# A change to a kernel

A Trainium2 kernel in raw Bass. Each change is traced through the code before it is run; then its result is given, and at the end why.

## The inputs

From the reference program:

~~~python
D_MODEL = 1024
BATCH = 1
SEQ = 256
DEPTH = 1
N_HEADS = 8
HEAD_DIM = 64
ATTN_WIDTH = N_HEADS * HEAD_DIM
ROPE_THETA = 10000.0
MOBA_BLOCK = 256
MOBA_TOPK = 3
Q_CHUNK = 64
SSM_GROUP_SIZE = 16
SSM_GROUPS = 32
SSM_WIDTH = SSM_GROUPS * SSM_GROUP_SIZE
SSM_STATE = 64
DT_MIN = 0.001
DT_MAX = 0.1
IN_WIDTH = SSM_WIDTH + 3 * ATTN_WIDTH + 2 * D_MODEL
N_EXPERTS = 32
TOP_K = 4
D_FF = D_MODEL
SWIGLU_ALPHA = 1.702
SWIGLU_LIMIT = 7.0
MOE_BLOCK = 128
NORM_EPS = 1e-6
NEG_INF = -1e30
DEPTH_2 = 2
NEG_INF_2 = -1e30
TINY = 1e-30
D_FF_2 = 2816
Q_BLOCK = 128
MLA_HEADS = 8
MLA_NOPE = 64
MLA_ROPE = 32
MLA_V = 64
MLA_Q_LORA = 256
MLA_KV_LORA = 128
GLA_HEADS = 4
GLA_DK = 64
GLA_DV = 128
GLA_GATE_RANK = 16
GLA_GATE_TAU = 16.0
GLA_CHUNK = 64
NSA_HEADS = 16
NSA_KV_GROUPS = 4
NSA_HEAD_DIM = 64
NSA_CMP_LEN = 32
NSA_CMP_STRIDE = 16
NSA_CMP_HIDDEN = 128
NSA_SEL_LEN = 64
NSA_TOP_N = 16
NSA_WINDOW = 512
NSA_Q_BLOCK = 64
NSA_FORCE_SCORE = 1e4
HY_IN = sum(HY_SPLITS)
def setup_inputs(seed=0):
    out = dict(first_inputs(seed))
    for name, value in second_inputs(seed + 1).items():
        if name != "x":
            out[name + "_2"] = value
    return out
def setup_inputs(seed=0):
    import zlib
    import numpy as np
    out = dict(_drawn_inputs(seed))
    spreads = {}
    factors = {'ffn_post_g': 3.179,
     'ssm_lam_re': 200.0,
     'b_gate': 8.0,
     'b_up': 8.0,
     'b_down': 8.0,
     'ffn_norm_2': 3.745,
     'mix_norm_2': 3.271,
     'mla_q_norm_2': 8.0,
     'mla_kv_norm_2': 8.0,
     'gla_b_a_2': 3.35,
     'gla_out_norm_2': 7.688,
     'nsa_pos_k_2': 21.42,
     'final_norm_2': 22.846,
     'nsa_pos_v_2': 23.142,
     'ssm_c_re': 4.657}
    for name, (base, spread) in spreads.items():
        noise = np.random.default_rng([zlib.crc32(name.encode()), seed]).standard_normal(out[name].shape)
        drawn = base * np.exp(spread * noise) if base else spread * noise
        out[name] = jnp.asarray(drawn.astype(out[name].dtype))
    for name, factor in factors.items():
        out[name] = (out[name] * factor).astype(out[name].dtype)
    return out
~~~

## The kernel

This version passes the check below. Parts that the changes do not touch are left out, as marked.

~~~python
from contextlib import ExitStack
import numpy as np
import concourse.bass as bass
from concourse import mybir
F32 = mybir.dt.float32
F32R = mybir.dt.float32r
BF16 = mybir.dt.bfloat16
I32 = mybir.dt.int32
ALU = mybir.AluOpType
ACT = mybir.ActivationFunctionType
AX_X = mybir.AxisListType.X
P = 128
S = 256
# ... lines 14 to 18 left out
TINY = 1e-30
E = 32
# ... lines 21 to 44 left out
FFN_POS = {m: p for p, m in enumerate(FFN_DOWNS)}
# ... lines 46 to 89 left out
PARAM_AT, PARAM_W = offsets(PARAMS)
CONST_AT, CONST_W = offsets(CONSTS)
ANGLE_AT, ANGLE_W = offsets([(n, w) for n, _, _, w in ANGLES])
# ... lines 93 to 96 left out
SIGNALS = """small_loaded step_dve step_act step_pool
# ... lines 98 to 101 left out
 heads_T heads_T_act heads_T_dve score_ready negmax exp_done p_norm pT_ready pT_copied o_ready o_copied
# ... lines 103 to 114 left out
ROUTER_PE = {n: i + 1 for i, n in enumerate(["folded 0", "folded 1", "router_ready", "places_ready 1", "places_ready 2", "order_sum", "weights_T", "sorted_sum"])}
ROUTER_DVE = {n: i + 1 for i, n in enumerate(["folded_read 0", "folded_read 1", "chosen", "router_in", "keys_ready", "order_ready", "weights_ready", "flag_ready", "weights_T_done", "sorted_done"])}
class Steps:
    def __init__(self, engine, sem):
        self.engine, self.sem, self.n = engine, sem, 0
    def mark(self, instruction):
        instruction.then_inc(self.sem, 1)
        self.n += 1
        return instruction
    def wait(self, at=None):
        self.engine.wait_ge(self.sem, self.n if at is None else at)
# ... lines 126 to 131 left out
        self.src, self.lo, self.width, self.slot, self.at, self.free, self.sem, self.landed = src, lo, width, slot, at, free, sem, landed
class Batch:
    def __init__(self, q, k, v, out, low=None, first=True, last=True, gate=None, cmp=None):
        self.q, self.k, self.v, self.out, self.low, self.first, self.last, self.gate, self.cmp = q, k, v, out, low, first, last, gate, cmp
        self.n = self.pair = self.first_n = self.first_pair = None
def plan_ring(sig):
# ... lines 138 to 188 left out
    before = list(order)
# ... lines 190 to 230 left out
    for at, j in enumerate(NSA_ORDER):
# ... lines 232 to 238 left out
def par(k, name, a=None, b=None):
    lo, hi = PARAM_AT[name]
    return k["params"][:, lo + (a or 0):(lo + b if b is not None else hi)]
def con(k, name, a=None, b=None):
    lo, hi = CONST_AT[name]
    return k["consts"][:, lo + (a or 0):(lo + b if b is not None else hi)]
def spread(ap, n):
    return ap.unsqueeze(1).to_broadcast([ap.shape[0], n, ap.shape[1]])
def spread_last(ap, n):
    return ap.unsqueeze(2).to_broadcast([ap.shape[0], ap.shape[1], n])
# ... lines 249 to 252 left out
def cond_vector(k, dve):
# ... lines 254 to 256 left out
    k["vs"].mark(dve.tensor_tensor(k["cond"][:, KT:2 * KT], k["cond"][:, 0:KT], k["cond"][:, 2 * KT:3 * KT], ALU.mult))
    k["vs"].mark(dve.memset(k["one_row"][:, :], 1.0))
    k["vs"].mark(dve.memset(k["quarter"][:, :], float(np.float32(TURN * 0.25))))
    for i, value in enumerate((ROUND, -ROUND)):
# ... lines 261 to 265 left out
def ada_tensor(k, pe, j):
# ... lines 267 to 269 left out
    bank = k["ps"][(4, 0, 1)[g]]
    pe.wait_ge(k["landed"][it.slot], it.landed)
    for kk, kt in enumerate(ADA_PARTS[part]):
        for c in range(4):
            at = kk * ADA_GROUP + c * 512
            mm = pe.matmul(bank[32 * c:32 * c + 32, :], k["cond"][:, KT + kt:KT + kt + 1].to_broadcast([P, 32]), k["ring"][it.slot][:, at:at + 512], start=kt == 0, stop=kt == KT - 1)
    mm.then_inc(s["ada_ready"], 1)
def ada_step_tensor(k, pe, i):
# ... lines 278 to 280 left out
    bank = k["ps"][g]
    pe.wait_ge(it.sem, it.landed)
    for c in range(4):
        at = it.at + c * 512
        mm = pe.matmul(bank[32 * c:32 * c + 32, :], k["cond"][:, KT + kt:KT + kt + 1].to_broadcast([P, 32]), k["ring"][it.slot][:, at:at + 512], start=kt == 0, stop=kt == KT - 1)
    mm.then_inc(s["ada_ready"], 1)
def ada_vector(k, dve, g):
    s, vs = k["sig"], k["vs"]
# ... lines 289 to 294 left out
    r, bank = k["ada_r"][:, g, :], k["ps"][(4, 0, 1)[g]]
# ... lines 296 to 300 left out
    if plus:
        lo, hi = plus
        vs.mark(dve.scalar_tensor_tensor(out=r[lo:hi, :], in0=r[lo:hi, :], scalar=1.0, in1=gain[lo:hi, :], op0=ALU.add, op1=ALU.mult))
    if times:
        lo, hi = times
        vs.mark(dve.tensor_tensor(r[lo:hi, :], r[lo:hi, :], gain[lo:hi, :], ALU.mult))
# ... lines 307 to 324 left out
def ada_wide_tensor(k, pe, i):
# ... lines 326 to 330 left out
    sel = con(k, "ident")[:, 32 * c:32 * c + 1].to_broadcast([P, P])
# ... lines 332 to 338 left out
def angles_vector(k, dve):
    s = k["sig"]
    vs = k["vs"]
# ... lines 342 to 344 left out
    for name, col, freq, w in ANGLES:
        lo, hi = ANGLE_AT[name]
        vs.mark(dve.tensor_scalar(ang[:, lo:hi], con(k, freq), k["posf"][:, col:col + 1], None, ALU.mult))
# ... lines 348 to 357 left out
        vs.mark(dve.scalar_tensor_tensor(out=ang, in0=turns, scalar=-part, in1=ang, op0=ALU.mult, op1=ALU.add))
# ... lines 359 to 389 left out
def token_scale_vector(k, dve, i):
# ... lines 391 to 394 left out
    dve.reciprocal(k["ss"][:, 4:6], k["ss"][:, 2:4]).then_inc(s["xn_ready"], 2)
# ... lines 396 to 436 left out
def norm_rows_vector(k, dve, i):
    s = k["sig"]
    vs = k["vs"]
# ... lines 440 to 442 left out
    vs.mark(dve.reciprocal(k["ss"][:, 4:6], k["ss"][:, 2:4]))
# ... lines 444 to 471 left out
        bank = k["ps"][banks[u % len(banks)]][:, 0:d.shape[1]]
# ... lines 473 to 481 left out
def rows_read_scalar(k, act, dsts, j):
    s = k["sig"]
    for t, done in enumerate((s["proj_act"], s["proj_dve"])):
# ... lines 485 to 550 left out
def rope_rotate(eng, steps, dst, src, nh, half, cos, sin, tmp):
# ... lines 552 to 554 left out
    lo, hi = src[:, :, 0:half], src[:, :, half:2 * half]
    steps.mark(eng.tensor_tensor(a, lo, cb, ALU.mult))
    steps.mark(eng.tensor_tensor(b, hi, sb, ALU.mult))
    steps.mark(eng.tensor_tensor(c, hi, cb, ALU.mult))
# ... lines 559 to 563 left out
def angle(k, table, name, p=P):
    lo, hi = ANGLE_AT[name]
    return table[0:p, lo:hi]
def ssm_prep_vector(k, dve):
    s, vs, w = k["sig"], k["vs"], k["ssm_small"]
# ... lines 569 to 591 left out
def ssm_mix_vector(k, dve):
    s, vs, w = k["sig"], k["vs"], k["ssm_small"]
# ... lines 594 to 608 left out
    vs.mark(dve.reciprocal(t3, t2))
# ... lines 610 to 630 left out
    vs = k["vs"]
# ... lines 632 to 659 left out
    s, vs = k["sig"], k["vs"]
# ... lines 661 to 666 left out
        vs.mark(dve.scalar_tensor_tensor(out=a[:, jj, :], in0=time, scalar=ssm_state(k, 6, q * SSM_Q + jj), in1=b[:, jj, :], op0=ALU.mult, op1=ALU.subtract))
    vs.wait()
    for jj in range(SSM_Q):
        vs.mark(dve.scalar_tensor_tensor(out=a[:, jj, :], in0=time, scalar=ssm_state(k, 7, q * SSM_Q + jj), in1=a[:, jj, :], op0=ALU.mult, op1=ALU.add))
# ... lines 671 to 698 left out
    s, vs = k["sig"], k["vs"]
# ... lines 700 to 709 left out
    s, vs = k["sig"], k["vs"]
# ... lines 711 to 719 left out
def ssm_vector(k, dve, tiles):
    s, vs = k["sig"], k["vs"]
    n = SSM_TILES
    C = k["ssm_c"]
    for j in tiles:
        q, jj = divmod(j, SSM_Q)
        A = k["ssm_a"][j % 2]
        decay = k["ssm_small"][:, 3 * n + j:3 * n + j + 1].to_broadcast([P, S])
# ... lines 728 to 751 left out
    lo = PARAM_AT["d_skip"][0]
    dve.scalar_tensor_tensor(out=k["ysT"][:, q, :], in0=k["uT"][:, q, :], scalar=k["params"][:, lo + q:lo + q + 1],
                             in1=k["ps"][6 + q % 2][:, 0:S], op0=ALU.mult, op1=ALU.add).then_inc(s["gelu_in"], 1)
def ssm_tensor(k, pe):
# ... lines 756 to 770 left out
    def outputs(q):
# ... lines 772 to 777 left out
        for n_, (c, trig, part) in enumerate(((0, 0, 0), (1, 1, 1), (2, 0, 1), (2, 1, 0))):
# ... lines 779 to 791 left out
        lo = it.at + (kt % 4) * 512
# ... lines 793 to 839 left out
    k["vs"].mark(dve.tensor_tensor(y, y, k["ssm_sig"][:, b, :], ALU.mult))
    k["vs"].wait()
def rows_turn_tensor(k, pe, jobs):
    s = k["sig"]
    pe.wait_ge(s["rows_dve"], 2)
    pe.wait_ge(s["wide_read"], 2)
    pe.wait_ge(s["ada_rows"], 3)
    for j, pieces in enumerate(jobs):
        if j == 2:
            pe.wait_ge(s["glu_sig"], 2)
        for src, n, col in pieces:
            p = src.shape[0]
            mm = pe.transpose(k["ps"][j][0:n, col:col + p], src, con(k, "ident")[0:p, 0:p])
        mm.then_inc(s["heads_T"], 1)
def turn_read(k, eng, jobs, base, parity):
    s = k["sig"]
    for j, (dst, n, cols, *gain) in enumerate(jobs):
        b = base + j
        if b % 2 != parity:
            continue
        eng.wait_ge(s["heads_T"], b + 1)
        src = k["ps"][b % 4][0:n, 0:cols]
        if parity == 0:
            eng.activation(dst, src, ACT.Copy, scale=gain[0] if gain else 1.0).then_inc(s["heads_T_act"], 1)
        elif gain:
            eng.tensor_scalar(dst, src, gain[0], None, ALU.mult).then_inc(s["heads_T_dve"], 1)
        else:
            eng.tensor_copy(dst, src).then_inc(s["heads_T_dve"], 1)
def turn_one(k, pe, pieces, bank):
    for src, n, col in pieces:
        p = src.shape[0]
        mm = pe.transpose(k["ps"][bank][0:n, col:col + p], src, con(k, "ident")[0:p, 0:p])
    mm.then_inc(k["sig"]["heads_T"], 1)
def turned_copy(k, eng, scalar, job, bank, ready):
    s = k["sig"]
    dst, n, cols, *gain = job
    src = k["ps"][bank][0:n, 0:cols]
    eng.wait_ge(s["heads_T"], ready)
    if scalar:
        eng.activation(dst, src, ACT.Copy, scale=gain[0] if gain else 1.0).then_inc(s["heads_T_act"], 1)
    elif gain:
        eng.tensor_scalar(dst, src, gain[0], None, ALU.mult).then_inc(s["heads_T_dve"], 1)
    else:
        eng.tensor_copy(dst, src).then_inc(s["heads_T_dve"], 1)
def turned(k, eng, total):
    eng.wait_ge(k["sig"]["heads_T_act"], total // 2)
    eng.wait_ge(k["sig"]["heads_T_dve"], total // 2)
def attend_batches(batches, first_batch, first_pair, first_banks):
    pair = first_pair
    for n, u in enumerate(batches):
        u.n, u.pair, u.banks = first_batch + n, pair, 2 * ((first_banks + n) % 3)
        u.first_n, u.first_pair = first_batch, first_pair
        pair += u.last
    return batches
def low_at(pair):
    return pair - HEADS // 2
def out_bank(k, u, single):
    return k["ps"][6] if single else k["ps"][6 + u.pair % 2]
def attend_tensor(k, pe, batches, out_free=None, between=None, after=None, fill=None, single=False):
    s = k["sig"]
    fill = fill or {}
    mask, ident = k["mask_b"][:, 0, :], k["mask_b"][:, 1, :]
    def masks(u, banks):
        ends = [[banks[side][:, lo + keys - P:lo + keys] for side in range(2)] for lo, keys in ((0, P), (P, S))]
        if u.q(0, 0).shape[0] == HD:
            for end in ends:
                for half in range(2):
                    for side in range(2):
                        rows = slice(HD * side, HD * (side + 1))
                        mm = pe.matmul(end[side][:, HD * half:HD * (half + 1)], k["mask_h"][rows, half, :], ident[rows, rows], start=False, stop=True, skip_group_check=True)
        else:
            for end in ends:
                for side in range(2):
                    mm = pe.matmul(end[side], ident, mask, start=False, stop=True, skip_group_check=True)
        return mm
    def score(u):
        if u.n - u.first_n >= 3:
            pe.wait_ge(s["pT_copied"], u.n - 2)
        banks = [k["ps"][u.banks + side] for side in range(2)]
        for lo, keys, t in ((0, P, 0), (P, S, 1)):
            for side in range(2):
                pe.matmul(banks[side][:, lo:lo + keys], u.q(side, t), u.k(side, keys), start=t == 0, stop=False, skip_group_check=True)
        masks(u, banks).then_inc(s["score_ready"], 1)
    def turn(u):
        for t, blocks in enumerate(((0,), (1, 2))):
            pe.wait_ge(s["p_norm"], 2 * u.n + t + 1)
            for side in range(2):
                for b in blocks:
                    mm = pe.transpose(k["ps"][u.banks + side][:, b * P:(b + 1) * P], k["prob"][:, u.n % 2, side, b * P:(b + 1) * P], con(k, "ident"))
        mm.then_inc(s["pT_ready"], 1)
    def weigh(u):
        pe.wait_ge(s["pT_copied"], u.n + 1)
        if single and u.pair - u.first_pair >= 1:
            pe.wait_ge(s["o_copied"], u.pair)
        elif u.first and u.pair - u.first_pair >= 2:
            pe.wait_ge(s["o_copied"], u.pair - 1)
            if u.low is not None:
                pe.wait_ge(s["o_low"], low_at(u.pair) - 2 + 1)
        elif u.first and out_free is not None:
            pe.wait_ge(*out_free)
        o = out_bank(k, u, single)
        end = u.last and u.cmp is None
        for side in range(2):
            pe.matmul(o[HD * side:HD * (side + 1), 0:S], u.v(side, 0), k["probT"][:, u.n % 2, side, 0:S], start=u.first, stop=False)
        for side in range(2):
            mm = pe.matmul(o[HD * side:HD * (side + 1), P:S], u.v(side, 1), k["probT"][:, u.n % 2, side, S:S + P], start=False, stop=end)
        if u.cmp is not None:
            mm = pe.matmul(o[:, 0:S], u.cmp[0], u.cmp[1], start=False, stop=True)
        if u.last:
            mm.then_inc(s["o_ready"], 1)
    score(batches[0])
    if between is not None:
        between()
    score(batches[1])
    for n, u in enumerate(batches):
        if n + 2 < len(batches):
            if ("score", n + 2) in fill:
                fill["score", n + 2]()
            score(batches[n + 2])
        if ("turn", n) in fill:
            fill["turn", n]()
        turn(u)
        if n >= 1:
            weigh(batches[n - 1])
        if after is not None and n in after:
            after[n]()
    if "weigh" in fill:
        fill["weigh"]()
    weigh(batches[-1])
def attend_vector(k, dve, batches, ending=None, fill=None, between=None):
    s, vs = k["sig"], k["vs"]
    def maxima(u):
        st = k["att"][:, u.n % 3, :, :, :]
        banks = k["banks"][:, u.banks:u.banks + 2, :]
# ... lines 974 to 993 stand in the diff
        low_part(dve, u.low, k["ps"][6 + u.pair % 2][:, 0:S], u.out).then_inc(s["o_low"], 1)
    maxima(batches[0])
    if between is not None:
        between()
    maxima(batches[1])
    for n, u in enumerate(batches):
        normalise(u)
        if fill is not None and n in fill:
            fill[n]()
        if n + 2 < len(batches):
            maxima(batches[n + 2])
        if n >= 2 and batches[n - 2].last and u.low is not None:
            low(batches[n - 2])
    if batches[-1].low is not None:
        if ending is not None:
            ending()
        for u in batches[-2:]:
            if u.last:
                low(u)
def attend_scalar(k, act, batches, ending=None, single=False):
    s = k["sig"]
    def exps(u):
        st = k["att"][:, u.n % 3, :, :, :]
# ... lines 1017 to 1027 stand in the diff
    def out(u):
        act.wait_ge(s["o_ready"], u.pair + 1)
        act.activation(u.out, out_bank(k, u, single)[:, 0:S], ACT.Copy).then_inc(s["o_copied"], 1)
    exps(batches[0])
    for n, u in enumerate(batches):
        if n + 1 < len(batches):
            exps(batches[n + 1])
        elif ending is not None:
            ending()
        turned_copy(u)
        if n >= 1 and batches[n - 1].last:
            out(batches[n - 1])
    out(batches[-1])
def moba_batches(k):
    out = []
    for h in range(0, HEADS, 2):
        out.append(Batch(
            q=lambda side, t, h=h: k["qT"][HD * side:HD * (side + 1), h // 2, t * P:(t + 1) * P],
            k=lambda side, n, h=h: k["kT"][HD * side:HD * (side + 1), h // 2, 0:n],
            v=lambda side, t, h=h: k["v"][:, t, (h + side) * HD:(h + side + 1) * HD],
            out=k["yaT"][:, h // 2, :]))
    return attend_batches(out, 0, 0, 0)
def mla_batches(k):
    out = []
    for h in range(0, MLA_H, 2):
        out.append(Batch(
            q=lambda side, t, h=h: k["mqT"][0:MLA_QK, h + side, t * P:(t + 1) * P],
            k=lambda side, n, h=h: k["mkT"][h // 2][0:MLA_QK, side * S:side * S + n],
            v=lambda side, t, h=h: k["mkv"][:, t, (h + side) * P + MLA_NOPE:(h + side + 1) * P],
            out=k["cat_hi"][:, h // 2, :], low=k["cat_lo"][:, h // 2, :]))
    return attend_batches(out, 4, 4, 2)
def nsa_batches(k):
    out = []
    for h in range(0, NSA_H, 2):
        g, at = h // (NSA_H // NSA_G), 3 * h
        for br, (kT, v) in enumerate(((k["ksT"], k["nkv"]), (k["kwT"], k["nwv"]))):
            quad = 32 * (h // 2 % 4)
            out.append(Batch(
                q=lambda side, t, h=h: k["nqT"][HD * side:HD * (side + 1), h // 2, t * P:(t + 1) * P],
                k=lambda side, n, g=g, kT=kT: kT[HD * side:HD * (side + 1), g, 0:n],
                v=lambda side, t, g=g, v=v: v[:, t, NSA_G * HD + g * HD:NSA_G * HD + (g + 1) * HD],
                out=k["cat_hi"][:, h // 2, :], low=k["cat_lo"][:, h // 2, :], first=br == 0, last=br == 1,
                gate=lambda side, t, at=at, br=br: k["gates"][:, t, at + 3 * side + 1 + br:at + 3 * side + 2 + br],
                cmp=(k["vcmp"][quad:quad + 32, h // 8, :], k["cpT"][quad:quad + 32, h // 8, :]) if br == 1 else None))
    return attend_batches(out, 8, 8, 2)
MERGE_SPLITS = ["hT", 0, 1, "ys", 2, 3, "ya", *range(4, 12), *(f"out{i}" for i in range(4))]
MERGE_AT = {name: i + 1 for i, name in enumerate(MERGE_SPLITS)}
def merge_item(p):
    return f"merge{p // 3}" if isinstance(p, int) else f"w_out{int(p[3:]) // 2}"
def merge_columns(p):
    return 2048 * (p % 3) if isinstance(p, int) else 2048 * (int(p[3:]) % 2)
def merge_plain(k, p):
    lo = merge_columns(p)
    return k["ring"][k["plan"][merge_item(p)].slot][:, lo:lo + 2048]
def merge_low(k, p):
    slot, lo = k["plan"][merge_item(p)].slot, merge_columns(p)
    return k["rests"][slot][:, lo:lo + 2048] if lo < 4096 else k["ends"][slot][:, :]
def merge_high(k, p):
    if isinstance(p, int):
        return k["merge_rooms"][p % 4]
    return (k["merge_rooms"][1], k["ends"][1][:, :], k["ends"][2][:, :], k["merge_rooms"][0])[int(p[3:])]
def merge_split_high(k, act, p):
    s = k["sig"]
    if p in range(3):
        it = k["plan"][f"merge0_{p}"]
        act.wait_ge(it.sem, it.landed)
    else:
        it = k["plan"][merge_item(p)]
        act.wait_ge(k["landed"][it.slot], it.landed)
    if isinstance(p, int) and p >= 4:
        act.wait_ge(s["merge_ready"], p - 3)
    elif p in ("out0", "out3"):
        act.wait_ge(s["merge_ready"], 10)
    act.activation(merge_high(k, p), merge_plain(k, p), ACT.Copy).then_inc(s["in_w_hi"], 1)
def merge_split_low(k, dve, p):
    s = k["sig"]
    dve.wait_ge(s["in_w_hi"], MERGE_AT[p])
    low_part(dve, merge_low(k, p), merge_plain(k, p), merge_high(k, p)).then_inc(s["in_w_lo"], 1)
def rows_split_high(k, act, name, rows):
    act.activation(k[name + "_hi"][:, :, :], rows, ACT.Copy).then_inc(k["sig"]["in_w_hi"], 1)
# ... lines 1108 to 1122 left out
def merge_part_tensor(k, pe, p):
# ... lines 1124 to 1135 left out
    hi, lo = merge_high(k, p), merge_low(k, p)
    for kk in range(4):
        kt = 4 * (r % 2) + kk if r < 2 else kk
        w = [part[:, kk * 512:(kk + 1) * 512] for part in (hi, lo)]
        for t in range(TT):
# ... lines 1141 to 1144 left out
            h = [k[f"{rows}_{part}"][:, kt, t * P:(t + 1) * P] for part in ("hi", "lo")]
# ... lines 1146 to 1200 left out
    s, vs = k["sig"], k["vs"]
# ... lines 1202 to 1213 left out
def mix_out_tensor(k, pe, half, t, c):
# ... lines 1215 to 1222 left out
    hi, lo = merge_high(k, f"out{2 * half + c}"), merge_low(k, f"out{2 * half + c}")
    for kk in range(4):
        w = [part[:, kk * 512:(kk + 1) * 512] for part in (hi, lo)]
# ... lines 1226 to 1362 left out
def post_norm_vector(k, dve, src, done, base, row):
    s, vs = k["sig"], k["vs"]
# ... lines 1365 to 1377 left out
    vs.mark(dve.reciprocal(k["ss"][:, 4:6], k["ss"][:, 2:4]))
# ... lines 1379 to 1390 left out
def moe_norm_vector(k, dve):
    s, vs = k["sig"], k["vs"]
# ... lines 1393 to 1407 left out
    vs.mark(dve.reciprocal(k["ss"][:, 4:6], k["ss"][:, 2:4]))
# ... lines 1409 to 1448 left out
def moe_plan():
    units, events, plan = [], [], []
    for a in range(MOE_SWEEPS):
        new, done = len(units), len(events)
        for p, kind in enumerate(MOE_KINDS):
            spans = MOE_SPANS[kind]
            group = [Unit(len(units) + j, p, at, width) for j, (at, width) in enumerate(spans[a] if a < len(spans) else ())]
# ... lines 1456 to 1473 left out
def moe_stream():
    out, last = [], {}
    for a, plan in enumerate(MOE_PLAN):
# ... lines 1477 to 1491 left out
MOE_PLACE = {piece: n for n, piece in enumerate(MOE_STREAM)}
MOE_TAIL = [n for n, piece in enumerate(MOE_STREAM) if piece[0] == 0][-2:]
assert [MOE_STREAM[n] for n in MOE_TAIL] == [(0, E - 1, 4), (0, E - 1, 5)] and MOE_KINDS[-1] == "L"
MOE_FRONT = range(3, 8)
MOE_ENDS = [piece for n, piece in enumerate(MOE_STREAM) if piece[0] == 0][-MOE_RING:]
# ... lines 1497 to 1524 left out
    lo = PARAM_AT["router_w"][0]
    act.wait_ge(s["gcol_done"], 2)
    for kt in range(KT):
        ins = act.activation(k["wr"][:, kt * E:(kt + 1) * E], k["params"][:, lo + kt * E:lo + (kt + 1) * E], ACT.Copy, scale=router_gain(k, kt))
    ins.then_inc(s["gcol_done"], 1)
def router_const_tensor(k, pe):
    s = k["sig"]
    lo = PARAM_AT["router_w"][0]
    for kt in range(KT):
        mm = pe.matmul(k["ps"][3][:, 0:E], router_shift(k, kt).to_broadcast([P, P]), k["params"][:, lo + kt * E:lo + (kt + 1) * E], start=kt == 0, stop=kt == KT - 1)
# ... lines 1535 to 1547 left out
def router_stats_vector(k, dve):
    s, vs = k["sig"], k["vs"]
# ... lines 1550 to 1562 left out
    vs.mark(dve.reciprocal(k["ss"][:, 4:6], k["ss"][:, 2:4]))
# ... lines 1564 to 1568 left out
        ins = dve.tensor_scalar(k["ones"][:, t, 0:MOE_SLOTS], con(k, "time", u.at, u.at + MOE_SLOTS), k["place"][:, t, FIRST_EXPERT:FIRST_EXPERT + 1],
                                k["ss"][:, 4 + t:5 + t], ALU.is_equal, ALU.mult)
# ... lines 1571 to 1595 left out
    bank = k["ps"][6]
# ... lines 1597 to 1602 left out
    bank = k["ps"][5]
# ... lines 1604 to 1609 left out
def sort_tensor(k, pe):
    s = k["sig"]
    pe.wait_ge(s["router_dve"], ROUTER_DVE["weights_ready"])
    for kind, rows in enumerate((k["place"], k["wtok"])):
# ... lines 1614 to 1630 left out
def router_vector(k, dve):
    s, vs = k["sig"], k["vs"]
# ... lines 1633 to 1637 left out
        vs.mark(dve.scalar_tensor_tensor(out=lg[:, t, :], in0=k["ps"][6][:, t * E:(t + 1) * E], scalar=k["ss"][:, 4 + t:5 + t], in1=k["router_c"][:, :], op0=ALU.mult, op1=ALU.add))
    vs.wait()
    for t in range(TT):
        vs.mark(dve.max(out=k["top8"][:, t, :], in_=lg[:, t, :]))
    vs.wait()
    fourth = k["top8"][:, :, TOP_K - 1:TOP_K].to_broadcast([P, TT, E])
# ... lines 1644 to 1650 left out
    vs.mark(dve.tensor_tensor(cum, cum, k["stat"][:, 1, 0:2].unsqueeze(2).to_broadcast([P, TT, E]), ALU.add))
    vs.wait()
    vs.mark(dve.scalar_tensor_tensor(out=k["level"][:, :, :], in0=cum, scalar=TOP_K + 0.5, in1=k["level"][:, :, :], op0=ALU.is_lt, op1=ALU.mult))
# ... lines 1654 to 1658 left out
    vs.mark(dve.scalar_tensor_tensor(out=k["keys"][0:w, :], in0=k["ps"][6][0:w, 2 * E:3 * E], scalar=float(E), in1=con(k, "tie_row")[0:w, :], op0=ALU.mult, op1=ALU.add))
    vs.mark(dve.scalar_tensor_tensor(out=k["counts"][0:w, 1:2], in0=k["ps"][7][0:w, 0:1], scalar=float(E), in1=con(k, "tie_col")[0:w, :], op0=ALU.mult, op1=ALU.add))
# ... lines 1661 to 1670 left out
        vs.mark(dve.scalar_tensor_tensor(out=k["place"][:, t, :], in0=k["ps"][5][:, t * E:(t + 1) * E], scalar=1.0, in1=k["chosen"][:, t, :], op0=ALU.add, op1=ALU.mult))
# ... lines 1672 to 1683 left out
    vs.mark(dve.reciprocal(k["stat"][:, 0, 6:8], k["stat"][:, 0, 4:6]))
    vs.wait()
    for t in range(TT):
        ins = dve.tensor_scalar(k["wtok"][:, t, :], k["wtok"][:, t, :], k["stat"][:, 0, 6 + t:7 + t], None, ALU.mult)
# ... lines 1688 to 1698 left out
def bias_split_vector(k, dve):
    s, vs = k["sig"], k["vs"]
    lo, hi = slice(E, 2 * E), slice(2 * E, 3 * E)
# ... lines 1702 to 1707 left out
    vs.mark(dve.tensor_copy(parts[hi, :], r[hi, :]))
    vs.mark(dve.tensor_copy(parts[lo, :], r[lo, :]))
    vs.wait()
    vs.mark(dve.tensor_tensor(r[hi, :], r[hi, :], parts[hi, :], ALU.subtract))
    vs.wait()
    dve.tensor_copy(parts[hi, :], r[hi, :]).then_inc(s["moe_bias"], 1)
# ... lines 1714 to 1732 left out
def low_part(dve, lo, x, hi):
    return dve.tensor_tensor(lo, x, hi.bitcast(F32), ALU.subtract)
# ... lines 1735 to 1787 left out
def gather_tensor(k, pe, g):
    s = k["sig"]
    lo, hi = gather_columns(g)
# ... lines 1791 to 1793 left out
    for kt in range(KT):
        for t in range(TT):
            at = kt % 4 * P
            mm = pe.matmul(k["ps"][4 + kt // 4][:, at + lo:at + hi], k["x"][:, t, kt * P:(kt + 1) * P], k["ones"][:, t, lo:hi], start=t == 0, stop=t == TT - 1)
        if kt % 4 == 3:
            mm.then_inc(s["moe_xe"], 1)
def moe_tensor(k, pe, sweep, part="whole"):
    s = k["sig"]
    plan = MOE_PLAN[sweep]
    def gate_up(e, between):
        v, u = e.v, e.unit
        q, n = u.n // 2, u.width
        bank = k["ps"][v % 2]
# ... lines 1807 to 1812 left out
        for kh in range(2):
            w = {j // 2: moe_piece(k, pe, sweep, u.p, j) for j in e.gate_parts[kh]}
            for kk in range(4):
                kt = 4 * kh + kk
                for c, (i, h) in enumerate(tiles):
# ... lines 1818 to 1825 left out
        for c, (i, h) in enumerate(tiles):
            at = (2 * i + h) * 512
            mm = pe.matmul(bank[n * c:n * (c + 1), :], k["perm_b"][0:3 * E, u.p:u.p + 1].to_broadcast([3 * E, n]), k["b_parts"][0:3 * E, at:at + 512], start=False, stop=True)
# ... lines 1829 to 1835 left out
    def down(e):
# ... lines 1837 to 1843 left out
        bank = k["ps"][2 + u.n % 2]
        for f in range(4):
# ... lines 1846 to 1851 left out
            for c, piece in enumerate(w):
# ... lines 1853 to 1930 left out
        ins = dve.tensor_tensor(total, total, k["ps"][base + half][:, :], ALU.add)
# ... lines 1932 to 1941 left out
def moe_vector(k, dve, sweep, part="whole"):
    s, ms = k["sig"], k["ms"]
    plan = MOE_PLAN[sweep]
    def slots(at, n, times):
        return con(k, "time", at, at + n).unsqueeze(1).to_broadcast([P, times, n])
# ... lines 1947 to 1964 left out
        bank = k["ps"][v % 2]
# ... lines 1966 to 1972 left out
        ms.mark(dve.scalar_tensor_tensor(out=k["moe_up"][:, :], in0=k["moe_up"][:, :], scalar=1.0, in1=k["moe_gate"][:, :], op0=ALU.add, op1=ALU.mult))
# ... lines 1974 to 2005 left out
def moe_scalar(k, act, sweep, part="whole", ends=False):
# ... lines 2007 to 2009 left out
    def gathered(g):
        q = max(g - 1, 0)
        lo, hi = gather_columns(g)
        if q >= 2:
            act.wait_ge(s["moe_gu"], units[2 * (q - 1)].first)
        for kt in range(KT):
# ... lines 2016 to 2018 left out
            ins = act.activation(k["xeT"][:, q % 2, kt, lo:hi], k["ps"][4 + kt // 4][:, at + lo:at + hi], ACT.Identity, scale=router_gain(k, kt), bias=router_shift(k, kt))
# ... lines 2020 to 2067 left out
def moe_sync(k, sp, sweep):
    s = k["sig"]
    e = {}
    for n in range(len(MOE_AHEAD), len(MOE_STREAM)):
# ... lines 2072 to 2086 left out
        if n == MOE_TAIL[0]:
# ... lines 2088 to 2090 left out
            for lo in (0, half):
                for c, m in enumerate(MOE_TAIL):
# ... lines 2093 to 2099 left out
FIRST_BANK = {3: 0, 6: 0, **{i: 2 * (FFN_STEPS * q % 2) for q, i in enumerate(FFN_NORM)}}
FFN_LAST = FFN_STEPS - 1
def ffn_turns():
# ... lines 2103 to 2106 left out
    def pair(m):
        for n, room in enumerate((3, 0, 1, 3, 0, 1, 0 if m + 2 == FFN_STEPS else 3)):
# ... lines 2109 to 2143 left out
def room_free(s, q, what):
    at = [n for n, (_, each) in enumerate(FFN_TURNS) if each == what][0]
    room = FFN_TURNS[at][0]
    before = [each for r, each in FFN_TURNS[:at] if r == room]
# ... lines 2148 to 2150 left out
        q, before = q - 1, [each for r, each in FFN_TURNS if r == room]
# ... lines 2152 to 2188 left out
    lo = 2 * (FFN_PARITY[m] ^ q % 2)
# ... lines 2190 to 2196 left out
def step_rows(k, q, m):
    if m in FFN_PAIRS:
        return [pair_banks(k, q, m)[0], k["behind"][:, 2560:3072]]
    if m - 1 in FFN_PAIRS:
        return [k["gate"], k["joined"][:, :]]
# ... lines 2202 to 2211 left out
def sum_room(k, name):
    return {"S1": k["gate"], "S3": k["behind"][:, 2560:3072], "S2": k["joined"][:, :], "S4": k["behind"][:, 2048:2560]}[name]
def ffn_tensor(k, pe, q, nxt=None):
# ... lines 2215 to 2290 left out
        rows, bank = gated_rows(k, m), turn_back_bank(k, q, m)
# ... lines 2292 to 2295 left out
    def down(m):
# ... lines 2297 to 2307 left out
        if last:
            for u, (t, half) in enumerate(quarters(q < 3)):
# ... lines 2310 to 2354 left out
def ffn_vector(k, dve, q, gain):
    s, vs = k["sig"], k["vs"]
# ... lines 2357 to 2386 left out
    def sums_low():
        for n, name in enumerate(FFN_SUMS):
# ... lines 2389 to 2412 left out
    def join(m, name):
        a, b, c, d = pair_banks(k, q, m)
        first, fifth = k["behind"][:, 2048:2560], k["behind"][:, 2560:3072]
        keep = k["gate"]
# ... lines 2417 to 2536 left out
def ffn_scalar(k, act, q, gain, following=None):
# ... lines 2538 to 2556 left out
    def sums_high():
        for n, name in enumerate(FFN_SUMS):
# ... lines 2559 to 2561 left out
        form, bank = (("A11 B11", 0), ("S4 B22", 2))[n]
# ... lines 2563 to 2636 left out
def final_vector(k, dve):
    s, vs = k["sig"], k["vs"]
# ... lines 2639 to 2649 left out
    def finish(t):
        dve.wait_ge(s["root"], 8 + t + 1)
        vs.mark(dve.reciprocal(k["ss"][:, 4 + t:5 + t], k["ss"][:, 2 + t:3 + t]))
# ... lines 2653 to 2693 left out
def lora_squares_scalar(k, act, t):
    s = k["sig"]
    act.wait_ge(*((s["proj_act"], HY_BASE // 2 + 1) if t == 0 else (s["proj_dve"], HY_BASE // 2 + 1)))
    for c, (lo, w) in enumerate(((0, Q_LORA), (Q_LORA, KV_LORA))):
# ... lines 2698 to 2703 left out
def lora_norm_vector(k, dve):
    s, vs = k["sig"], k["vs"]
# ... lines 2706 to 2709 left out
    vs.mark(dve.reciprocal(k["small"][:, 8:12], k["small"][:, 4:8]))
    vs.wait()
    for t in range(TT):
        for c, (lo, w) in enumerate(((0, Q_LORA), (Q_LORA, KV_LORA))):
# ... lines 2714 to 2737 left out
        bank = lora_bank(k, u)
# ... lines 2739 to 2756 left out
def mla_rows(k, eng, steps, t, done, tmp):
# ... lines 2758 to 2764 left out
    kr1 = kr.unsqueeze(1)
# ... lines 2766 to 2797 left out
        lo = 64 * hh
# ... lines 2799 to 2821 left out
        lo = 64 * hh
# ... lines 2823 to 2835 left out
def gla_gate_vector(k, dve, between):
    s, vs = k["sig"], k["vs"]
# ... lines 2838 to 2857 left out
    for c in range(2):
        b = k["gb"][:, c, :].rearrange("p (n i) -> p n i", n=NCH)
        last = b[:, :, CHUNK - 1:CHUNK].to_broadcast([P, NCH, CHUNK])
# ... lines 2861 to 2877 left out
    s, vs = k["sig"], k["vs"]
# ... lines 2879 to 2889 left out
def gla_norm_vector(k, dve):
    s, vs = k["sig"], k["vs"]
# ... lines 2892 to 2894 left out
    vs.mark(dve.reciprocal(k["small"][:, 24:32], k["small"][:, 16:24]))
# ... lines 2896 to 2908 left out
    s, vs = k["sig"], k["vs"]
# ... lines 2910 to 2971 left out
def gla_turned_vector(k, dve):
    s = k["sig"]
    for b in range(2):
        dve.wait_ge(s["heads_T_act"], HY_HALF + 7 + b + 1)
        hi, lo = gla_turn_jobs(k)[1][b]
        low_part(dve, lo, k["ps"][b][:, :], hi).then_inc(s["heads_T_dve"], 1)
# ... lines 2978 to 3025 left out
def gate_part(k, name):
# ... lines 3027 to 3029 left out
    at = 1024 if name == "hi" else 1536
    return k["ends"][slot][:, at:at + KT * 3 * NSA_H]
def gates_high(k, act):
# ... lines 3033 to 3035 left out
    act.activation(gate_part(k, "hi"), gate_part(k, "plain"), ACT.Copy).then_inc(s["gate_sig"], 1)
def gates_low(k, dve):
    s = k["sig"]
    dve.wait_ge(s["gate_sig"], 1)
    low_part(dve, gate_part(k, "lo"), gate_part(k, "plain"), gate_part(k, "hi")).then_inc(s["gate_in"], 1)
def gates_tensor(k, pe):
# ... lines 3042 to 3045 left out
    for kt in range(KT):
        w = [gate_part(k, part)[:, kt * n:(kt + 1) * n] for part in ("hi", "lo")]
# ... lines 3048 to 3103 left out
    vs = k["vs"]
# ... lines 3105 to 3129 left out
def cmp_heads_vector(k, dve):
    s, vs = k["sig"], k["vs"]
# ... lines 3132 to 3134 left out
    for side in range(2):
        vs.mark(dve.tensor_scalar(k["vcmp"][:, :, side * HD:(side + 1) * HD], k["ps"][7][:, 0:2 * HD].rearrange("p (a b) -> p a b", a=2), con(k, "pair_rows", side, side + 1), None, ALU.mult))
# ... lines 3137 to 3142 left out
    s, vs = k["sig"], k["vs"]
# ... lines 3144 to 3149 left out
def cmp_weights_vector(k, dve):
    s, vs = k["sig"], k["vs"]
# ... lines 3152 to 3169 left out
    vs.mark(dve.tensor_scalar(k["cs"][:, :, :], k["cs"][:, :, :], TINY, None, ALU.max))
    vs.wait()
    vs.mark(dve.reciprocal(k["cs"][:, :, :], k["cs"][:, :, :]))
# ... lines 3173 to 3190 left out
        ins = act.activation(k["gates"][:, t, :], k["ps"][7][:, 48 * t:48 * (t + 1)], ACT.Sigmoid, scale=k["ss"][:, 4 + t:5 + t])
# ... lines 3192 to 3202 left out
def program(nc, src, out):
    ctx = ExitStack()
    with ctx:
# ... lines 3206 to 3259 left out
        k["gate"], k["sg"], k["up"] = work[:, 1024:1536], work[:, 1536:2048], work[:, 2048:2560]
# ... lines 3261 to 3329 left out
        place(a, "prob", [P, 2, 2, 3 * P])
# ... lines 3331 to 3402 left out
        place2(a, second, "prob", [P, 2, 2, 3 * P])
# ... lines 3404 to 3435 left out
        for name, shape in (("prob", [P, 2, 2, 3 * P]), ("probT", [P, 2, 2, 3 * P])):
# ... lines 3437 to 3442 left out
        lo = PARAM_AT["ffn_g"][0]
        for q in range(4):
            gain["ffn", q] = k["params"][:, lo + q * KT:lo + (q + 1) * KT]
        lo = PARAM_AT["mix_g"][0]
# ... lines 3447 to 3625 left out
                each["vs"] = Steps(dve, s["step_dve"]) if each is k else k["vs"]
# ... lines 3627 to 3641 left out
            k["vs"].mark(dve.tensor_copy(k["mask_b"][:, 0, :], con(k, "causal")))
            k["vs"].mark(dve.tensor_copy(k["mask_b"][:, 1, :], con(k, "ident")))
            k["vs"].mark(dve.tensor_copy(k["mask_h"][:, :, :].rearrange("p a b -> p (a b)"), con(k, "causal_keys")))
# ... lines 3645 to 3927 left out
def expert_pieces(gate, up, down_):
    n = gate.shape[0]
    both = np.stack([w.reshape(n, 2, 4, P, MOE_STEPS, 2, 256) for w in (gate, up)], axis=6)
# ... lines 3931 to 3933 left out
def ffn_pieces(gate, up, down_):
    n = gate.shape[1] // STEP_COLS
    both = np.stack([w.reshape(KT, P, n, STEP_COLS) for w in (gate, up)], axis=3)
# ... lines 3937 to 3970 left out
def layout(a):
# ... lines 3972 to 4009 left out
    for g in range(3):
        cols = slice(g * ADA_GROUP, (g + 1) * ADA_GROUP)
        by_kt = by_tile(w["ada_w"][:, cols])
        for part, kts in enumerate(ADA_PARTS):
# ... lines 4014 to 4020 left out
    arr["merge"] = np.stack([flat(cols(gate, c), cols(branch, c)) for c in range(2) for gate, branch in ((gs, w["w_ssm_branch"]), (ga, w["w_attn_branch"]))])
# ... lines 4022 to 4031 left out
    for j, it in enumerate(items):
# ... lines 4033 to 4045 left out
def kernel(**inputs):
# ... lines 4047 to 4050 left out
    src = {n: nc.dram_tensor(f"in_{n}", v.shape, mybir.dt.from_np(v.dtype), kind="ExternalInput").ap() for n, v in arrays.items()}
# ... lines 4052 to 4055 left out
~~~

## The check

Each version is built for the chip and then run in the instruction-level simulator with its race detector on. The run must end, and the outputs must be finite and agree with the reference within bounds. A version can fail by a data race, a semaphore race, a deadlock, NaN or inf, wrong values, a read of memory that it has not written, or a refusal by the build. The simulator fills memory that was never written with NaN and refuses most reads of bytes that still belong to an earlier tile.

## Change 1, to the kernel above

~~~diff
--- before.py
+++ after.py
@@ -974,20 +974,26 @@
         dve.wait_ge(s["score_ready"], u.n + 1)
         dve.tensor_reduce(st[:, 1, 0, :], banks[:, :, 0:P], AX_X, ALU.max, negate=True)
         dve.tensor_reduce(st[:, 1, 1, :], banks[:, :, P:3 * P], AX_X, ALU.max, negate=True).then_inc(s["negmax"], 1)
+    def inverse(sums, out):
+        vs.mark(dve.tensor_scalar(sums, sums, TINY, None, ALU.max))
+        vs.wait()
+        vs.mark(dve.reciprocal(out, sums))
+        vs.wait()
     def normalise(u):
         st = k["att"][:, u.n % 3, :, :, :]
-        dve.wait_ge(s["exp_done"], u.n + 1)
-        vs.mark(dve.tensor_scalar(st[:, 2, :, :], st[:, 2, :, :], TINY, None, ALU.max))
-        vs.wait()
-        vs.mark(dve.reciprocal(st[:, 3, :, :], st[:, 2, :, :]))
-        vs.wait()
+        if u.gate is not None:
+            dve.wait_ge(s["exp_done"], 2 * u.n + 2)
+            inverse(st[:, 2, :, :], st[:, 3, :, :])
         for t, (lo, hi) in enumerate(((0, P), (P, 3 * P))):
-            for side in range(2):
-                p = k["prob"][:, u.n % 2, side, lo:hi]
-                if u.gate is not None:
+            if u.gate is None:
+                dve.wait_ge(s["exp_done"], 2 * u.n + t + 1)
+                inverse(st[:, 2, t, :], st[:, 3, t, :])
+                p = k["prob"][:, u.n % 2, :, lo:hi]
+                ins = dve.tensor_tensor(p, p, st[:, 3, t, :].unsqueeze(2).to_broadcast([P, 2, hi - lo]), ALU.mult)
+            else:
+                for side in range(2):
+                    p = k["prob"][:, u.n % 2, side, lo:hi]
                     ins = dve.tensor_scalar(p, p, st[:, 3, t, side:side + 1], u.gate(side, t), ALU.mult, ALU.mult)
-                else:
-                    ins = dve.tensor_scalar(p, p, st[:, 3, t, side:side + 1], None, ALU.mult)
             ins.then_inc(s["p_norm"], 1)
     def low(u):
         dve.wait_ge(s["o_copied"], u.pair + 1)
@@ -1017,11 +1023,11 @@
         act.wait_ge(s["negmax"], u.n + 1)
         if u.n - u.first_n >= 2:
             act.wait_ge(s["pT_ready"], u.n - 1)
-        for side in range(2):
-            for t, (lo, hi) in enumerate(((0, P), (P, 3 * P))):
+        for t, (lo, hi) in enumerate(((0, P), (P, 3 * P))):
+            for side in range(2):
                 ins = act.activation(k["prob"][:, u.n % 2, side, lo:hi], k["ps"][u.banks + side][:, lo:hi], ACT.Exp, bias=st[:, 1, t, side:side + 1],
                                      accum_out=st[:, 2, t, side:side + 1])
-        ins.then_inc(s["exp_done"], 1)
+            ins.then_inc(s["exp_done"], 1)
     def turned_copy(u):
         act.wait_ge(s["pT_ready"], u.n + 1)
         act.activation(k["probT"][:, u.n % 2, :, :], k["banks"][:, u.banks:u.banks + 2, 0:3 * P], ACT.Copy).then_inc(s["pT_copied"], 1)
~~~

### Trace

1. The hunks in order.
- Hunk 1a adds `inverse(sums, out)` on VectorE: max with `TINY`, `vs.wait()`, reciprocal, `vs.wait()`. It touches `att` rows 2 and 3 and `step_dve`.
- Hunk 1b changes `normalise`. Gated batches wait `exp_done >= 2n+2` and invert all four sums. Ungated batches wait `2n+t+1` per `t`, invert `st[:, 2, t, :]`, and scale `prob[:, n%2, :, lo:hi]` with one `tensor_tensor` against a broadcast of `st[:, 3, t, :]`. It touches `exp_done`, `p_norm`, `prob` and `att`.
- Hunk 2 swaps the loops in `exps` to `t` outer and `side` inner, and increments `exp_done` once per `t`. It touches `prob`, PSUM banks `u.banks + side`, and `att` rows 1 and 2.

2. Counts of `exp_done`. Batch numbers are global: MoBA has n = 0..3 (first batch 0), MLA n = 4..7, and NSA n = 8..23 (8 head pairs × 2 branches). `exps` runs once per batch in order and now gives 2 increments, so batch n, tile t brings the value to 2n+t+1.
- n=0 waits 1, then 2.
- n=3 waits 7, then 8.
- n=4 waits 9, then 10.
- n=8 is gated and waits 18.
- n=23 waits 48.

Each wait equals the producer's value exactly, so none waits for a value that never arrives. `exp_done` appears in `SIGNALS` and in the two hunks; whether another function among the lines left out uses it cannot be seen.

3. Can different increments meet one wait? All printed increments come from ScalarE activations, each attached to the instruction itself. The Trainium skill, PSUM — Partial Sum Buffer, states that the ScalarE queue is strict FIFO and that an increment attached to an engine instruction fires at its completion. One producer adds 1 each time, so value 2n+t+1 has a single source, the `side=1` activation of (n, t).

4. Does that increment cover the `side=0` activation issued just before it? FIFO gives start order. The Trainium skill does not say outright that ScalarE instructions retire in that order. The `side=0` activation has the same length (128 columns for t=0, 256 for t=1) and runs ahead on the same in-order datapath, so its writes to `prob[.., 0, lo:hi]` and `st[:, 2, t, 0]` lead those of `side=1`. Before the swap, the last instruction of t=0 would have been in the middle of the sequence. The swap places both sides of t=0 ahead of the first increment, and that is what wait 2n+1 requires.

5. New overlap: VectorE works on t=0 of batch n while ScalarE still runs t=1 of batch n. Do the bytes meet?
- VectorE reads and writes `st[:, 2, 0, 0:2]`, writes `st[:, 3, 0, 0:2]`, and rewrites `prob[:, n%2, 0:2, 0:128]`.
- ScalarE reads `st[:, 1, 1, side]`, writes `st[:, 2, 1, side]`, and writes `prob[:, n%2, side, 128:384]`.
- In `prob`, with 384 elements per side, VectorE covers 0..127 and 384..511 of the slot, and ScalarE covers 128..383 and 512..767. The ranges interleave but share no element.
- In `att`, row 2 splits by t into elements 0..1 and 2..3.

Both tensors are named SBUF data here, and `normalise` reads no PSUM bank. The two footprints are disjoint.

6. A more serious question: `p_norm` now reaches 2n+1 before ScalarE has finished t=1. `turn(u)` waits `p_norm >= 2*u.n + t + 1` and for t=0 issues `pe.transpose(k["ps"][u.banks + side][:, 0:P], prob[..., 0:P], ident)`. It writes bank `u.banks + side`, columns 0..127, over all 128 partitions.

7. Before the change, that write was ordered after every exp of the batch. `p_norm` 2n+1 followed `dve.wait_ge(s["exp_done"], u.n + 1)`, whose increment came after all four activations. That wait is removed for ungated batches. The chain is now exp(t=0, side 1) → `exp_done` 2n+1 → inverse → `tensor_tensor` → `p_norm` 2n+1 → transposes for t=0. Nothing in it includes the t=1 activations, which read `k["ps"][u.banks + side][:, P:3*P]` in the same two banks.

8. Real numbers. For n=0, `u.banks = 2 * ((0 + 0) % 3) = 0`. TensorE waits `p_norm >= 1`, then writes bank 0 columns 0..127 and bank 1 columns 0..127. ScalarE reads bank 0 columns 128..383 and bank 1 columns 128..383, and these reads raise `exp_done` to 2. TensorE first depends on value 2 at its wait `p_norm >= 2`, which stands after the two t=0 transposes. For n=3 the banks are again 0 and 1. For n=4 they are `2 * (2 % 3) = 4` and 5. For n=7 they are `2 * (5 % 3) = 4` and 5.

9. Does another TensorE wait ahead of `turn(n)` close the gap?
- `score(n+2)` waits `pT_copied >= n` only when n+2-first_n >= 3. That value comes from `turned_copy(n-1)`. On ScalarE the order is `exps(0)`, `exps(1)`, `turned_copy(0)`, `exps(2)`, `turned_copy(1)`, so `exps(n)` precedes `turned_copy(n-1)`. For n = first+1, and for first+2 only where a further batch exists, this orders the transposes after `exps(n)`.
- With four batches, `score(n+2)` exists only for positions 0 and 1. Position 1 waits `pT_copied >= first+1`, which follows `exps(first+1)`, so it is covered.
- At position 2, `turn` follows `weigh(0)`, which waits `pT_copied >= first+1`. `exps(first+2)` comes after that copy, so position 2 is not covered.
- At position 3, `turn` follows `weigh(1)`, which waits `pT_copied >= first+2`. That copy precedes `exps(first+3)`, so position 3 is not covered.
- At position 0, `score(2)` has no wait. The bodies of `between` and `fill` are left out.

At least positions 2 and 3 of MoBA and MLA show no printed ordering.

10. Is it a fault when the columns are disjoint? The Trainium skill, PSUM — Partial Sum Buffer, states that a TensorE write and a ScalarE read on one bank and quadrant collide even at different addresses, and that PSUM must be guarded by bank. Both accesses span all four quadrants of the same bank. The timing also makes overlap plausible: two 256-column activations with pointer bias take roughly 0.5 µs each, while the VectorE chain is three short instructions. This is an unordered PSUM bank conflict.

11. Gated NSA batches wait 2n+2 before any `p_norm` increment, so their transposes stay behind all four exps.

12. Other places.
- `p_norm` still rises twice per batch.
- `vs.wait()` separates max, reciprocal and the scaling.
- The broadcast operand is [128, 2, hi-lo] with a zero last step. It starts at partition 0, as `p` does, and is the same form as `spread_last`.
- Both sides' reciprocals are written by `inverse` before the read, so the values are unchanged.
- Reuse of the `prob` slot is held by `pT_ready >= n-1`.
- No space is added.

13. Weighing. Counts, shapes and values hold, and no deadlock appears. The one fault is the t=0 transpose writing banks `u.banks` and `u.banks+1` while the t=1 exps read them, in the ungated MoBA and MLA batches. The missing order is structural, so it does not depend on the schedule. It is met first in MoBA, at n=0 unless an unseen wait covers it, and otherwise at n=2 on banks 4 and 5. The forecast is a data race as a PSUM bank conflict, with a pass remaining possible only if conflicts are judged by byte.

Verdict before the run: it fails with a data race (chance of passing: 17 in 100).

### Result

The version failed with a data race.

~~~text
PsumBankConflict: PSUM bank conflict (core 0): PE WRITE(bank) and the earlier Activation READ(bank) both use PSUM bank 0, partitions 0-31, and nothing orders them: the earlier instruction is Activation instruction #72 and engine PE is only synchronized with Activation instructions through #71.
Prior Instruction I-7972 : ACT Activation out=[dt.float32@prob_set+128:[[1536, 128], [1, 256]], dt.float32@att_set+10:[[48, 128], [1, 1]]] in=[dt.float32@bank_set+128:[[4096, 128], [1, 256]], dt.float32@att_set+6:[[48, 128], [1, 1]], 1, 0] func=ActivationFunctionType.Exp 
Current Instruction I-20416 :  PE Matmult wait:S[p_norm]>=1 out=[dt.float32@bank_set:[[4096, 128], [1, 128]]] in=[dt.float32@consts_set:[[1584, 128], [1, 128]], dt.float32@prob_set:[[1536, 128], [1, 128]]] start_tensor_calc=True stop_tensor_calc=True is_transpose=True tile_size=(128, 128) tile_position=(0, 0) 
~~~

## Trying a fix

Steps 6 to 9 found this fault, and the unseen `fill` does not cover n=0. Activation #72 is `side=0`, t=1, reading bank 0 from column 128; PE, released by `p_norm` >= 1, knows Activation only through #71. `turn` must wait for both t=1 exps itself, leaving VectorE's early start intact.

~~~diff
--- before.py
+++ after.py
@@ -922,4 +922,6 @@
         masks(u, banks).then_inc(s["score_ready"], 1)
     def turn(u):
+        if u.gate is None:
+            pe.wait_ge(s["exp_done"], 2 * u.n + 2)
         for t, blocks in enumerate(((0,), (1, 2))):
             pe.wait_ge(s["p_norm"], 2 * u.n + t + 1)
~~~

Value 2n+2 is raised by the last of the four exps of batch n, so the transposes follow every read of both banks. Those exps themselves wait only on `negmax` n+1 and `pT_ready` n-1, both raised before TensorE reaches this wait, so no deadlock is added. Further `exp_done` increments come from ScalarE after the counted ones. The remaining risk is a left-out user of `exp_done` or a second fault hidden by the first; both look small. Chance of passing: 90 in 100.

The patched version passed the check.

The run confirms that the wait clears the reported conflict and exposes no other fault in the simulator; the patched version was not run on a chip. It cures the fault and keeps VectorE's early start, giving up the overlap of t=0 transposes with t=1 exps. The forecast's "both raised before TensorE reaches this wait" is false for `negmax`: VectorE may raise it later. No deadlock follows: `score(u)` is issued before `turn(u)`, and the exps of batch n wait for no transpose of batch n.

## Why change 1 failed

The deciding rule is the one that step 10 takes from the PSUM page: two engines must not meet in one bank and quadrant at once, whatever the addresses. Before the change, `dve.wait_ge(s["exp_done"], u.n + 1)` followed all four activations, so every `p_norm` increment did too. A chip would be harmed whenever the two accesses overlap in time: by that page, `PSUM_COLLISION` is raised and colliding reads mostly return wrong data (not run).

The trace in hindsight. The forecast was right. Steps 6 and 7 found the lost order, step 8 gave the reported batch and bank, and step 10 decided the case with the bank rule.

Step 9 left position 0 open on the unseen `between` and `fill` bodies; the message shows they do not cover it. The doubt of step 13 is settled: conflicts are judged by bank, not by byte. Steps 2, 4 and 12 rested in part on left-out lines or inference. The patched version keeps the lines they judge and passes, which supports them in the simulator. No run showed the gaps at positions 2 and 3 by themselves; the patch covers them with the same wait.

To carry over. When a completion semaphore is split so that a consumer starts on part of a batch, follow the earlier increment through every downstream wait to the next PSUM access that it releases. Check that this access is still ordered, by that chain or by another wait, against every other engine's reads and writes of the same bank and quadrant, even at disjoint columns.
